# A change to a kernel

A Trainium2 kernel in raw Bass. Each change is traced through the code before it is run; then its result is given, and at the end why.

## The inputs

From the reference program:

~~~python
D_MODEL = 1024
BATCH = 1
SEQ = 2048
DEPTH = 1
CHUNK = 64
ROPE_THETA = 10000.0
EPS = 1e-6
NEG_INF = -1e30
ATT_HEAD_DIM = 64
ATT_WIDTH = D_MODEL // 2
ATT_HEADS = ATT_WIDTH // ATT_HEAD_DIM
ATT_KV_HEADS = ATT_HEADS // 4
ATT_GROUP = ATT_HEADS // ATT_KV_HEADS
KV_WIDTH = ATT_KV_HEADS * ATT_HEAD_DIM
WINDOW = 128
WINDOW_CHUNKS = WINDOW // CHUNK
WIN_KEYS = WINDOW_CHUNKS * CHUNK
HGRN_WIDTH = D_MODEL - ATT_WIDTH
HGRN_EXPAND = 128
HGRN_HEADS = HGRN_WIDTH // HGRN_EXPAND
HGRN_HEAD_K = HGRN_EXPAND
HGRN_HEAD_V = HGRN_WIDTH // HGRN_HEADS
D_MIX = ATT_WIDTH + HGRN_WIDTH
_IN_SIZES = (ATT_WIDTH, KV_WIDTH, KV_WIDTH, ATT_WIDTH,
             HGRN_WIDTH, HGRN_WIDTH, HGRN_WIDTH, HGRN_WIDTH)
P_IN = int(sum(_IN_SIZES))
SPLIT_POINTS = tuple(int(v) for v in np.cumsum(_IN_SIZES)[:-1])
kernel_name = "hybrid_swa_sink_hgrn2_block"
_drawn_inputs = setup_inputs
def setup_inputs(seed: int = 0) -> dict:
    key = jax.random.key(seed)
    ks = jax.random.split(key, 8)
    x = jax.random.normal(ks[0], (BATCH, SEQ, D_MODEL), jnp.float32)
    w_norm_pre = 1.0 + 0.01 * jax.random.normal(ks[1], (DEPTH, D_MODEL), jnp.float32)
    w_in = jax.random.normal(ks[2], (DEPTH, D_MODEL, P_IN), jnp.float32) * D_MODEL ** -0.5
    attn_sinks = 0.5 * jax.random.normal(ks[3], (DEPTH, ATT_HEADS), jnp.float32)
    hgrn_lb = 0.1 * jax.random.normal(ks[4], (DEPTH + 1, HGRN_WIDTH), jnp.float32)
    hgrn_norm = 1.0 + 0.01 * jax.random.normal(ks[5], (DEPTH, HGRN_HEAD_V), jnp.float32)
    w_out = jax.random.normal(ks[6], (DEPTH, D_MIX, D_MODEL), jnp.float32) * D_MIX ** -0.5
    w_norm_post = 1.0 + 0.01 * jax.random.normal(ks[7], (DEPTH, D_MODEL), jnp.float32)
    return {"x": x, "w_norm_pre": w_norm_pre, "w_in": w_in, "attn_sinks": attn_sinks,
            "hgrn_lb": hgrn_lb, "hgrn_norm": hgrn_norm, "w_out": w_out,
            "w_norm_post": w_norm_post}
def setup_inputs(seed=0):
    import zlib
    import numpy as np
    out = dict(_drawn_inputs(seed))
    spreads = {}
    factors = {'w_norm_pre': 3.397, 'attn_sinks': 64.0, 'hgrn_norm': 37.797, 'w_norm_post': 46.243}
    for name, (base, spread) in spreads.items():
        noise = np.random.default_rng([zlib.crc32(name.encode()), seed]).standard_normal(out[name].shape)
        drawn = base * np.exp(spread * noise) if base else spread * noise
        out[name] = __import__('jax').numpy.asarray(drawn.astype(out[name].dtype))
    for name, factor in factors.items():
        out[name] = (out[name] * factor).astype(out[name].dtype)
    return out
~~~

## The kernel

This version passes the check below. Parts that the changes do not touch are left out, as marked.

~~~python
import math
from contextlib import ExitStack
import numpy as np
import concourse.bass as bass
from concourse import mybir
FP32 = mybir.dt.float32
FP32R = mybir.dt.float32r
INT32 = mybir.dt.int32
ALU = mybir.AluOpType
ACT = mybir.ActivationFunctionType
AX = mybir.AxisListType
P = 128
SEQ, D_MODEL = 2048, 1024
N = 512
TILES = SEQ // N
KT = D_MODEL // P
CHUNK = 64
CHUNKS = N // CHUNK
PAIRS = N // P
HEADS = 4
QT = 4
EPS = 1e-6
NEG_INF = -1e30
SCALE = 0.125
ROPE_THETA = 10000.0
K_TILE, V_TILE = 0, 1
# ... lines 27 to 29 left out
WT = OUT0 + KT
ROPE_TILES = [K_TILE] + [Q0 + j for j in range(QT)]
RAW_SLOTS = 4
SPLIT_SLOT = [s for r in (4, 4, 4, 4, 4, 4, 4, 3, 3) for s in range(r)]
SPLIT_SLOT = SPLIT_SLOT * (TILES - 1) + [w % 4 for w in range(WT)]
assert len(SPLIT_SLOT) == TILES * WT and OUT0 == 26
SCORES0 = Z0 + 3
PAIR0 = H0 + 3
XSQ = [s for s in range(PAIR0 + 3, OUT0) if (s - 1 - H0) % 4 != 0][:KT]
MIXA = {SCORES0 + CHUNKS + 3: (0, 1), SCORES0 + CHUNKS + 4: (2, 3)}
H_PARTS = {OUT0 + 1: (0, 1, 2), OUT0 + 2: (3, 4, 5), OUT0 + 3: (6, 7)}
XSUM = 2
LAST = [(b, k) for ks in (range(KT - 2), range(KT - 2, KT)) for b in (0, 1) for k in ks] + [(b, k) for b in (2, 3) for k in range(KT)]
def forget(h):
    return H0 + 4 * h
def query(h):
    return H0 + 4 * h + 1
def value(h):
    return H0 + 4 * h + 2
def gate(h):
    return H0 + 4 * h + 3
def before(i):
    return next((j for j in range(i - 1, -1, -1) if SPLIT_SLOT[j] == SPLIT_SLOT[i]), None)
def split_at(s):
    return [w for w in (s + 2, s + 3) if w - s == (2 if w % WT in (0, 1, 2, 31, 32, 33) else 3)]
def splits(t, s):
    return [t * WT + w for w in split_at(s) if 2 < t * WT + w < FRESH]
LATE = 6
FRESH = WT + LATE
DVE_LOW = range(3, FRESH)
FIRST_SPLIT = 2
ENTRY = [(w, k - lag, part) for first, last in ((0, 4), (4, 6), (6, 8)) for w in (K_TILE, V_TILE)
         for k in range(first, last + 1) for lag, part in ((0, 0), (1, 1), (1, 2)) if first <= k - lag < last]
Y_POOL = (0, 2)
class Count:
    def __init__(self, sem, per_tile):
        self.sem, self.per_tile = sem, per_tile
    def start(self, engine):
        engine.sem_inc(self.sem, self.per_tile)
    def after(self, tile, i):
        assert -self.per_tile <= i < self.per_tile
        return tile * self.per_tile + (self.per_tile + i + 1)
def hybrid_block(nc, x, x_rows, weights, cos, sin, vectors, w_post, squares, out, kept):
    ctx = ExitStack()
    with ctx:
        def sb(name, shape, dt=FP32):
            return ctx.enter_context(nc.sbuf_tensor(name, [P] + shape, dt))
        def sem(name):
            return ctx.enter_context(nc.semaphore(name))
        x_in = sb("x_in", [KT, N])
        h_hi, h_lo = sb("h_hi", [KT, N], FP32R), sb("h_lo", [KT, N], FP32R)
        mix_hi, mix_lo = sb("mix_hi", [KT, N], FP32R), sb("mix_lo", [KT, N], FP32R)
        w_raw = sb("w_raw", [RAW_SLOTS, KT, P])
        w_hi, w_lo = (sb(n, [max(SPLIT_SLOT) + 1, KT, P], FP32R) for n in ("w_hi", "w_lo"))
        q_gate = sb("q_gate", [2 * QT, N])
        queries = q_gate[:, 0:QT, :].rearrange("p q n -> p (q n)").rearrange(
            "p (h c j n) -> p h c j n", h=2, c=CHUNKS, j=2)
        k_t = sb("k_t", [2, CHUNK + N])
        v_t = sb("v_t", [CHUNK + N])
        cos_t, sin_t = sb("cos_t", [N]), sb("sin_t", [N])
        f_a, f_b, f_c, f_d = (sb(f"f_{c}", [N]) for c in "abcd")
        g_a, g_b = sb("g_a", [N]), sb("g_b", [N])
        q_mid, k_mid = sb("q_mid", [N]), sb("k_mid", [N])
        v_r, z_r, h_mix = sb("v_r", [N]), sb("z_r", [N]), sb("h_mix", [N])
        probs = sb("probs", [2, 4, P])
        probs_t = sb("probs_t", [N])
        v_tok = sb("v_tok", [P])
# ... lines 97 to 105 left out
        ident = sq_in[:, 0, :]
# ... lines 107 to 119 left out
        top, s_max, s_sum, s_inv, sink_d = (s_stats[:, i, :] for i in range(5))
        o_sq, o_scale = v_r, v_r
        o_sq_hi, o_sq_lo = mix_hi[:, KT - 1, :], mix_lo[:, KT - 1, :]
        pair_state = h_mix[:, :].rearrange("p (q n) -> p q n", q=PAIRS)
        y_stats = sb("y_stats", [16])
        y_sq, y_bias, y_scale = y_stats[:, 0:8], y_stats[:, 8:12], y_stats[:, 12:16]
        eps = sb("eps", [1])
        bank = [ctx.enter_context(nc.psum_tensor(f"bank{i}", [P, N], FP32)) for i in range(8)]
        score_b, probs_b, att_b, tok_b, pair_b = bank[3:]
        def acc(w):
            return bank[w % 3]
        y_bank = (score_b, bank[2], bank[0], bank[1]), (probs_b, att_b, tok_b, pair_b)
        x_quarter = [sem(f"x_quarter{k}") for k in range(0, KT, 2)]
        tables_loaded, x_head = sem("tables_loaded"), sem("x_head")
        w_loaded = [sem(f"w_loaded{i}") for i in range(RAW_SLOTS)]
        w_saved = [sem(f"w_saved{i}") for i in range(max(SPLIT_SLOT) + 1)]
        w_ready = [sem(f"w_ready{i}") for i in range(max(SPLIT_SLOT) + 1)]
        res_loaded = sem("res_loaded")
        stored = [sem(f"stored{i}") for i in range(2)]
        def count(name, per_tile):
            return Count(sem(name), per_tile)
        tile_done = count("tile_done", WT - 2)
        x_summed, y_done = count("x_summed", 1), count("y_done", 8)
        scored, turned, weighed = (count(n, CHUNKS) for n in ("scored", "turned", "weighed"))
        k_turned, v_turned, a_done, u_done = (count(n, HEADS) for n in ("k_turned", "v_turned", "a_done", "u_done"))
        o_done, o_summed = count("o_done", HEADS), count("o_summed", HEADS)
        hi_split, swapped = count("hi_split", WT), count("swapped", len(ROPE_TILES))
        gate_ln, gate_sig = (count(n, QT + HEADS) for n in ("gate_ln", "gate_sig"))
        f_ln, f_sig, f_log, f_exp = (count(n, HEADS) for n in ("f_ln", "f_sig", "f_log", "f_exp"))
        p_exp, p_turned = count("p_exp", CHUNKS), count("p_turned", CHUNKS)
        k_ready, v_ready, o_squared, o_rstd = (count(n, HEADS) for n in ("k_ready", "v_ready", "o_squared", "o_rstd"))
        mixa_hi, mixh_hi = count("mixa_hi", QT), count("mixh_hi", HEADS)
        x_squared, h_hi_done = count("x_squared", KT), count("h_hi_done", KT)
        y_squared, x_rstd, y_rstd = count("y_squared", 8), count("x_rstd", 1), count("y_rstd", 4)
        act_step = count("act_step", 2 * (QT + HEADS) + 2 * HEADS + HEADS + 1 + 4)
        tile_read = count("tile_read", OUT0)
# ... lines 156 to 159 left out
        m_sub, p_inv, gated = (count(n, CHUNKS) for n in ("m_sub", "p_inv", "gated"))
# ... lines 161 to 174 left out
        def loaded(sems, uses, tile, i, n=1):
            return (sems, tile * (16 * n * uses) + 16 * n * (i + 1))
        def wait_raw(engine, i):
            engine.wait_ge(w_loaded[i % RAW_SLOTS], 16 * (i // RAW_SLOTS + 1))
        def uses(slot, start, end):
            return SPLIT_SLOT[start:end].count(slot)
        def wait_saved(engine, i):
            slot = SPLIT_SLOT[i]
            engine.wait_ge(w_saved[slot], 32 * uses(slot, LATE, min(i, FRESH)))
        def wait_slot(engine, i):
            if before(i) is None:
                return
            tile, v = divmod(before(i), WT)
            if v in (OUT0 + 3, WT - 1):
                engine.wait_ge(y_done.sem, y_done.after(tile, 3 if v == OUT0 + 3 else 7))
            else:
                engine.wait_ge(tile_done.sem, tile_done.after(tile, v - (v > OUT0 + 3)))
        def wait_split(engine, tile, w):
            slot, i = SPLIT_SLOT[tile * WT + w], tile * WT + w
            if i < FRESH:
                engine.wait_ge(lo_split.sem, lo_split.after(tile, w))
            else:
                engine.wait_ge(w_ready[slot], 32 * uses(slot, FRESH, i + 1))
        def chunk(c, n=1):
            return slice(c * CHUNK, (c + n) * CHUNK)
        def by_pair(ap):
            return ap.rearrange("p (q n) -> p q n", q=PAIRS)
        def pair(p):
            return slice(p * P, (p + 1) * P)
# ... lines 204 to 206 left out
            def load_x(tile, k):
                if k == 0:
                    sp.wait_ge(h_lo_done.sem, h_lo_done.after(tile - 1, -1))
                    sp.wait_ge(x_squared.sem, x_squared.after(tile - 1, -1))
                    sp.wait_ge(finished.sem, finished.after(tile - 2, -1))
                    sp.wait_ge(finished_pool.sem, finished_pool.after(tile - 2, -1))
                sp.dma_start(x_in[:, k:k + 2, :],
                             x[bass.ts(tile, P), k * N:(k + 2) * N].rearrange("p (k n) -> p k n", n=N)).then_inc(x_quarter[k // 2], 16)
            def load_raw(i):
                if i >= RAW_SLOTS:
                    sp.wait_ge(lo_split.sem, lo_split.after(0, 0) + i - RAW_SLOTS)
                w, slot = i % WT, i % RAW_SLOTS
                sp.dma_start(w_raw[:, slot, :, :],
                             weights[w * P:(w + 1) * P, :].rearrange("p (k m) -> p k m", k=KT)).then_inc(w_loaded[slot], 16)
            def save_split(i):
                w, slot = i % WT, SPLIT_SLOT[i]
                sp.wait_ge(lo_split.sem, lo_split.after(0, 0) + i)
                for part, rows in ((w_hi, kept[0]), (w_lo, kept[1])):
                    sp.dma_start(rows[w * P:(w + 1) * P, :].rearrange("p (k m) -> p k m", k=KT),
                                 part[:, slot, :, :].bitcast(FP32)).then_inc(w_saved[slot], 16)
            def load_split(tile, w):
                slot = SPLIT_SLOT[tile * WT + w]
                wait_slot(sp, tile * WT + w)
                wait_saved(sp, tile * WT + w)
                for part, rows in ((w_hi, kept[0]), (w_lo, kept[1])):
                    sp.dma_start(part[:, slot, :, :].bitcast(FP32),
                                 rows[w * P:(w + 1) * P, :].rearrange("p (k m) -> p k m", k=KT)).then_inc(w_ready[slot], 16)
            def load_tables(t):
                sp.wait_ge(roped.sem, roped.after(t - 1, -1))
                sp.dma_start(cos_t[:, :], cos[bass.ts(t, P), :]).then_inc(tables_loaded, 16)
                sp.dma_start(sin_t[:, :], sin[bass.ts(t, P), :]).then_inc(tables_loaded, 16)
            def load_residual(t, half):
                k = half * KT // 2
                if t + 1 < TILES:
                    sp.wait_ge(h_lo_done.sem, h_lo_done.after(t + 1, k + KT // 2 - 1))
                else:
                    sp.wait_ge(h_lo_done.sem, h_lo_done.after(t, -1))
                    sp.wait_ge(x_squared.sem, x_squared.after(t, -1))
                    sp.wait_ge(finished.sem, finished.after(t - 1, -1))
                    sp.wait_ge(finished_pool.sem, finished_pool.after(t - 1, -1))
                sp.dma_start(x_in[:, k:k + KT // 2, :].rearrange("p (b h) n -> p b (h n)", h=2),
                             x_rows[bass.ds(t * N + half * 2 * P, 2 * P), :].rearrange("(b p) f -> p b f", p=P)).then_inc(res_loaded, 16)
# ... lines 249 to 280 left out
                sp.dma_start(out[bass.ds((TILES - 1) * N + b * P, P), cols[0] * N:(cols[-1] + 1) * N].rearrange("p (h n) -> p h n", n=N),
                              q_gate[:, 2 * b + cols[0]:2 * b + cols[-1] + 1, :]).then_inc(stored[b // 2], 16)
            sp.wait_ge(stored[0], 32 * (TILES + 1))
            sp.wait_ge(stored[1], 48 * TILES + 32)
        @block.tensor
        def _(pe):
            for c in (tile_done, x_summed, y_done, scored, turned, weighed, k_turned, v_turned, a_done, u_done, o_done, o_summed):
                c.start(pe)
            def sum_x(tile):
                pe.wait_ge(y_read.sem, y_read.after(tile, -4))
                pe.wait_ge(x_added.sem, x_added.after(tile, KT - 2))
                pe.matmul(probs_b[:, :], ones, x_acc[:, :], start=True, stop=True).then_inc(x_summed.sem, 1)
            def products(t, w, m, last):
                k, part = m // 3, m % 3
                s = SPLIT_SLOT[t * WT + w]
                stationary, moving = ((w_hi, h_hi), (w_lo, h_hi), (w_hi, h_lo))[part]
                mm = pe.matmul(acc(w)[:, :], stationary[:, s, k, :], moving[:, k, :],
                               start=(m == 0), stop=(m == 3 * KT - 1), skip_group_check=True)
                if last:
                    mm.then_inc(tile_done.sem, 1)
            def out_product(t, half, k, b, part):
                w = OUT0 + 4 * half + k // 2
                mix, weight = ((mix_hi, w_hi), (mix_lo, w_hi), (mix_hi, w_lo))[part]
                mm = pe.matmul(y_bank[half][b][:, :], mix[:, k, b * P:(b + 1) * P],
                               weight[:, SPLIT_SLOT[t * WT + w], (k % 2) * 4:(k % 2) * 4 + 4, :].rearrange("p a m -> p (a m)"),
                               start=(k == 0 and part == 0), stop=(k == KT - 1 and part == 2), skip_group_check=True)
                if k == KT - 1 and part == 2:
                    mm.then_inc(y_done.sem, 1)
                return mm
            def scores(t, c):
                if c == 0:
                    pe.wait_ge(roped.sem, roped.after(t, QT))
                    pe.wait_ge(y_read.sem, y_read.after(t, -1))
                else:
                    pe.wait_ge(m_sub.sem, m_sub.after(t, c - 1))
                for b in range(4):
                    g, hp = b // 2, b % 2
                    mm = pe.matmul(score_b[:, pair(b)], queries[:, hp, c, :, :].rearrange("p j n -> p (j n)"),
                                   k_t[:, g, chunk(c, 2)], start=True, stop=True)
                mm.then_inc(scored.sem, 1)
            def turn(t, c):
                pe.wait_ge(gated.sem, gated.after(t, c - 1))
                pe.transpose(att_b[:, 2 * P:3 * P], v_t[:, chunk(c, 2)], ident)
                pe.wait_ge(p_normed.sem, p_normed.after(t, c))
                for b in range(4):
                    mm = pe.transpose(probs_b[:, pair(b)], probs[:, c % 2, b, :], ident)
                mm.then_inc(turned.sem, 1)
            def weigh(t, c):
                pe.wait_ge(p_turned.sem, p_turned.after(t, c))
                for g in range(2):
                    mm = pe.matmul(att_b[64 * g:64 * g + 64, 0:2 * P], v_tok[:, 64 * g:64 * g + 64],
                                   probs_t[:, 2 * P * g:2 * P * (g + 1)], start=True, stop=True)
                mm.then_inc(weighed.sem, 1)
            def head_turn(t, h):
                pe.wait_ge(k_mid_done.sem, k_mid_done.after(t, h))
                pe.wait_ge(o_rstd.sem, o_rstd.after(t, h - 1))
                for p in range(PAIRS):
                    mm = pe.transpose(tok_b[:, pair(p)], k_mid[:, pair(p)], ident)
                mm.then_inc(k_turned.sem, 1)
                pe.wait_ge(tile_read.sem, tile_read.after(t, value(h)))
                pe.wait_ge(o_gated.sem, o_gated.after(t, h - 1))
                for p in range(PAIRS):
                    mm = pe.transpose(pair_b[:, pair(p)], v_r[:, pair(p)], ident)
                mm.then_inc(v_turned.sem, 1)
            def head_products(t, h):
                pe.wait_ge(v_ready.sem, v_ready.after(t, h))
                for p in range(PAIRS):
                    mm = pe.matmul(pair_b[:, pair(p)], k_mid[:, pair(p)], q_mid[:, pair(p)], start=True, stop=True)
                mm.then_inc(a_done.sem, 1)
                pe.wait_ge(k_ready.sem, k_ready.after(t, h))
                for p in range(PAIRS):
                    mm = pe.matmul(tok_b[:, pair(p)], kv_tok[:, 0, pair(p)], kv_tok[:, 1, pair(p)], start=True, stop=True)
                mm.then_inc(u_done.sem, 1)
            def head_out(t, h):
                pe.wait_ge(a_masked.sem, a_masked.after(t, h))
                pe.wait_ge(state_done.sem, state_done.after(t, h))
                for p in range(PAIRS):
                    pe.matmul(pair_b[:, pair(p)], kv_tok[:, 1, pair(p)], a_t[:, pair(p)],
                              start=True, stop=False, skip_group_check=True)
                    mm = pe.matmul(pair_b[:, pair(p)], read_state[:, p, :], q_mid[:, pair(p)],
                                   start=False, stop=True, skip_group_check=True)
                mm.then_inc(o_done.sem, 1)
            def head_sum(t, h):
                pe.wait_ge(o_low.sem, o_low.after(t, h))
                pe.matmul(tok_b[:, :], ones_r[:, :], o_sq_hi, start=True, stop=False, skip_group_check=True)
                pe.matmul(tok_b[:, :], ones_r[:, :], o_sq_lo, start=False, stop=True,
                          skip_group_check=True).then_inc(o_summed.sem, 1)
            def between(t, w, m):
# ... lines 369 to 380 left out
                    if w == gate(h) + 1 and m == 8:
                        head_products(t, h)
                    if w == gate(h) + 2 and m == 10:
                        head_out(t, h)
                    if w == gate(h) + 3 and m == 18:
                        head_sum(t, h)
                if m == 12 and 1 <= c <= CHUNKS:
                    weigh(t, c - 1)
            pe.wait_ge(dve_setup, 1)
            for i in range(8):
                pe.matmul(tok_b[:, 0:P], ones, ones, start=True, stop=True)
            for t in range(TILES):
                if t == 0:
                    for w, k, part in ENTRY:
                        if k == 0 and part == 0:
                            pe.wait_ge(y_read.sem, y_read.after(0, (2, 3)[w] - 8))
                            pe.wait_ge(hi_split.sem, hi_split.after(0, w))
                        if k == 0 and part == 1:
                            wait_split(pe, 0, w)
# ... lines 400 to 434 left out
                if t + 1 < TILES:
                    for w in range(4):
# ... lines 437 to 441 left out
                        if w < 3:
                            mm.then_inc(tile_done.sem, 1)
                else:
                    for b, k in LAST:
                        if b == 0 and k % 2 == 0:
                            wait_split(pe, t, OUT0 + 4 + k // 2)
                        for part in range(3):
                            out_product(t, 1, k, b, part)
        @block.scalar
        def _(act):
            for c in (hi_split, swapped, gate_ln, gate_sig, f_ln, f_sig, f_log, f_exp, p_exp, p_turned, k_ready, v_ready,
                      o_squared, o_rstd, mixa_hi, mixh_hi, x_squared, h_hi_done, y_squared, x_rstd, y_rstd, act_step):
                c.start(act)
            act.preload_act_table_set("natural_log_exp_and_others")
            for i in range(2):
                act.dma_start(sq_in[:, i, :], squares[:, i * P:(i + 1) * P]).then_inc(stored[1], 16)
            links = [0]
            def then(tile, instruction):
                instruction.then_inc(act_step.sem, 1)
                act.wait_ge(act_step.sem, act_step.after(tile, links[0]))
                links[0] += 1
            def split_hi(i):
                wait_slot(act, i)
                wait_saved(act, i)
                wait_raw(act, i)
                act.activation(w_hi[:, SPLIT_SLOT[i], :, :], w_raw[:, i % RAW_SLOTS, :, :], ACT.Copy).then_inc(hi_split.sem, 1)
            def log1p_exp(tile, src, dst):
                then(tile, act.activation(dst, src, ACT.Abs))
                then(tile, act.activation(dst, dst, ACT.Exp, scale=-1.0))
                return act.activation(dst, dst, ACT.Ln, bias=1.0)
            def gate_first(t, i):
                act.wait_ge(tile_read.sem, tile_read.after(t, Z0 + i if i < QT else gate(i - QT)))
                act.wait_ge(gate_done.sem, gate_done.after(t, i - 1))
                log1p_exp(t, g_b[:, :], g_a[:, :]).then_inc(gate_ln.sem, 1)
            def gate_second(t, i):
                act.wait_ge(gate_arg.sem, gate_arg.after(t, i))
                act.activation(g_a[:, :], g_a[:, :], ACT.Exp).then_inc(gate_sig.sem, 1)
            def exp_scores(t, c):
                act.wait_ge(m_sub.sem, m_sub.after(t, c))
                act.activation(sink_d[:, :], sink_d[:, :], ACT.Exp, scale=SCALE)
                act.activation(probs[:, c % 2, :, :], probs[:, c % 2, :, :], ACT.Exp, scale=SCALE).then_inc(p_exp.sem, 1)
            def rstd(tile, src, dst, width, bias=eps[:, :]):
                then(tile, act.activation(dst, src, ACT.Ln, scale=1.0 / width, bias=bias))
                return act.activation(dst, dst, ACT.Exp, scale=-0.5)
            def square_x(tile, k):
                act.wait_ge(x_quarter[k // 2], 16 * (tile + 1))
                if k:
                    act.wait_ge(x_added.sem, x_added.after(tile, k - 2))
                dst = x_acc if k == 0 else x_sq
                act.activation(dst[:, :], x_in[:, k, :], ACT.Square).then_inc(x_squared.sem, 1)
            def round_h(tile, k):
                act.activation(h_hi[:, k, :], x_in[:, k, :], ACT.Copy, scale=w_pre[:, k:k + 1]).then_inc(h_hi_done.sem, 1)
            def square_y(t, half, b):
                i = 4 * half + b
                act.wait_ge(y_done.sem, y_done.after(t, i))
                act.wait_ge(y_squared.sem, y_squared.after(t, i - 1))
                act.activation(f_c[:, :], y_bank[half][b][:, :], ACT.Square, accum_out=y_sq[:, i:i + 1]).then_inc(y_squared.sem, 1)
# ... lines 499 to 514 left out
            for t in range(TILES):
                links[0] = 0
                for s in range(WT):
# ... lines 518 to 539 left out
                    if kind == 0:
                        act.wait_ge(tile_read.sem, tile_read.after(t, forget(h)))
                        log1p_exp(t, f_b[:, :], f_a[:, :]).then_inc(f_ln.sem, 1)
                    if kind == 1:
                        act.wait_ge(f_scan.sem, f_scan.after(t, h))
                        act.activation(f_b[:, :], f_c[:, :], ACT.Exp, scale=-1.0)
                        act.activation(to_mid[:, h % 2, :], g_mid[:, :], ACT.Exp)
                        act.activation(to_end[:, h % 2, :], by_pair(f_c[:, :])[:, :, P - 1], ACT.Exp)
                        act.activation(f_d[:, :], f_c[:, :], ACT.Exp).then_inc(f_exp.sem, 1)
                    if kind == 3:
                        gate_first(t, QT + h)
                    if 1 <= c <= CHUNKS:
                        act.wait_ge(turned.sem, turned.after(t, c - 1))
                        act.activation(v_tok[:, :], att_b[:, 2 * P:3 * P], ACT.Copy)
                        act.activation(probs_t[:, :], probs_b[:, :], ACT.Copy).then_inc(p_turned.sem, 1)
                    if 0 <= c < 3:
                        exp_scores(t, c)
                    if z is not None:
                        gate_second(t, z)
                    if kind == 0:
                        act.wait_ge(f_arg.sem, f_arg.after(t, h))
                        act.activation(f_a[:, :], f_a[:, :], ACT.Exp).then_inc(f_sig.sem, 1)
                    if kind == 3:
                        gate_second(t, QT + h)
# ... lines 564 to 574 left out
                    for head in range(HEADS):
                        if s == gate(head):
                            act.wait_ge(k_turned.sem, k_turned.after(t, head))
                            act.activation(kv_tok[:, 0, :], tok_b[:, :], ACT.Copy).then_inc(k_ready.sem, 1)
                            act.wait_ge(v_turned.sem, v_turned.after(t, head))
                            act.activation(kv_tok[:, 1, :], pair_b[:, :], ACT.Copy).then_inc(v_ready.sem, 1)
                        if s == gate(head) + 2:
                            act.wait_ge(o_done.sem, o_done.after(t, head))
                            act.activation(o_sq_hi, pair_b[:, :], ACT.Square)
                            act.activation(o_sq[:, :], pair_b[:, :], ACT.Square).then_inc(o_squared.sem, 1)
                        if s == gate(head) + 3:
                            act.wait_ge(o_summed.sem, o_summed.after(t, head))
                            rstd(t, tok_b[:, :], o_scale[:, :], P).then_inc(o_rstd.sem, 1)
                    for j in MIXA.get(s, ()):
                        act.wait_ge(gated.sem, gated.after(t, CHUNKS - 1))
                        act.activation(mix_hi[:, j, :], q_gate[:, QT + j, :], ACT.Copy).then_inc(mixa_hi.sem, 1)
                    if s in XSQ and t + 1 < TILES:
                        square_x(t + 1, XSQ.index(s))
                    if s == OUT0 + 4:
                        for b in range(4):
# ... lines 595 to 611 left out
        def _(dve):
# ... lines 613 to 616 left out
            def then(tile, instruction):
                instruction.then_inc(dve_step.sem, 1)
                dve.wait_ge(dve_step.sem, dve_step.after(tile, links[0]))
                links[0] += 1
            def low_h(tile, k):
                dve.wait_ge(h_hi_done.sem, h_hi_done.after(tile, k))
                dve.scalar_tensor_tensor(h_lo[:, k, :], x_in[:, k, :], w_pre[:, k:k + 1], h_hi[:, k, :],
                                         ALU.mult, ALU.subtract).then_inc(h_lo_done.sem, 1)
            def split_lo(i):
                dve.wait_ge(hi_split.sem, hi_split.after(0, 0) + i)
                if i in (DVE_LOW.start, DVE_LOW.stop):
                    dve.wait_ge(lo_split.sem, lo_split.after(0, 0) + i - 1)
                s = SPLIT_SLOT[i]
                dve.tensor_tensor(w_lo[:, s, :, :], w_raw[:, i % RAW_SLOTS, :, :], w_hi[:, s, :, :], ALU.subtract).then_inc(lo_split.sem, 1)
# ... lines 631 to 662 left out
            def per_chunk(ap):
                return ap.rearrange("p (c n) -> p c n", n=CHUNK)
            def rope_turn(t, r):
                a, b = ((f_a, f_b), (f_c, f_d))[r % 2]
                if r == 0:
# ... lines 668 to 670 left out
                    then(t, dve.tensor_tensor(sin_t[:, :], sin_t[:, :], x_scale[:, :], ALU.mult))
                dve.wait_ge(swapped.sem, swapped.after(t, r))
                dve.wait_ge(k_mid_done.sem, k_mid_done.after(t, -1))
                dve.tensor_tensor(a[:, :], acc(ROPE_TILES[r])[:, :], cos_t[:, :], ALU.mult).then_inc(tile_read.sem, 1)
                then(t, dve.tensor_tensor(b[:, :], b[:, :], sin_t[:, :], ALU.mult))
                if r == 0:
                    for g in range(2):
                        rows = slice(64 * g, 64 * g + 64)
                        last = dve.tensor_tensor(k_t[rows, g, CHUNK:], a[rows, :], b[rows, :], ALU.add)
                else:
                    dve.wait_ge(stored[0], t * 32 + 32)
                    last = dve.tensor_tensor(queries[:, (r - 1) // 2, :, (r - 1) % 2, :], per_chunk(a[:, :]),
                                             per_chunk(b[:, :]), ALU.add)
                last.then_inc(roped.sem, 1)
            def gate_scale(t, w, i):
                dve.wait_ge(tile_done.sem, tile_done.after(t, w))
                dve.wait_ge(gate_done.sem, gate_done.after(t, i - 1))
                dve.tensor_tensor(g_b[:, :], acc(w)[:, :], x_scale[:, :], ALU.mult).then_inc(tile_read.sem, 1)
            def gate_first(t, i):
                dve.wait_ge(gate_ln.sem, gate_ln.after(t, i))
                dve.scalar_tensor_tensor(g_a[:, :], g_b[:, :], 0.0, g_a[:, :], ALU.min, ALU.subtract).then_inc(gate_arg.sem, 1)
            def gate_second(t, i, dst):
                dve.wait_ge(gate_sig.sem, gate_sig.after(t, i))
                if i < QT:
                    dve.tensor_tensor(dst, g_b[:, :], g_a[:, :], ALU.mult).then_inc(gate_done.sem, 1)
                else:
                    dve.scalar_tensor_tensor(dst, g_b[:, :], w_head, g_a[:, :], ALU.mult, ALU.mult).then_inc(gate_done.sem, 1)
            def mask_head(t, h):
                dve.wait_ge(a_done.sem, a_done.after(t, h))
                dve.tensor_scalar(read_state[:, 0, :], carry[:, h, :], to_mid[:, h % 2, 0:1], None, ALU.mult)
                dve.copy_predicated(by_pair(a_t[:, :]), causal.unsqueeze(1).broadcast_to([P, PAIRS, P]),
                                    by_pair(pair_b[:, :])).then_inc(a_masked.sem, 1)
            def carry_head(t, h):
# ... lines 704 to 707 left out
                for p in range(1, PAIRS):
# ... lines 709 to 712 left out
                    if p == PAIRS - 1:
                        last.then_inc(state_done.sem, 1)
                    then(t, follows)
                dve.tensor_scalar(carry[:, h, :], pair_state[:, PAIRS - 1, :], to_end[:, h % 2, PAIRS - 1:], None, ALU.mult)
            def gate_head(t, h):
                dve.wait_ge(gate_done.sem, gate_done.after(t, QT + h))
                dve.wait_ge(o_squared.sem, o_squared.after(t, h))
                dve.tensor_tensor(h_mix[:, :], pair_b[:, :], z_r[:, :], ALU.mult).then_inc(o_gated.sem, 1)
            def mix_head(t, h):
                dve.wait_ge(o_rstd.sem, o_rstd.after(t, h))
                dve.wait_ge(o_gated.sem, o_gated.after(t, h))
                dve.tensor_tensor(h_mix[:, :], h_mix[:, :], o_scale[:, :], ALU.mult).then_inc(head_mixed.sem, 1)
            def softmax_first(t, c):
                pr = probs[:, c % 2, :, :]
                src = score_b[:, :].rearrange("p (b m) -> p b m", b=4)
                dve.wait_ge(scored.sem, scored.after(t, c))
                if t == 0 and c == 0:
                    pr, src = pr[:, :, CHUNK:], src[:, :, CHUNK:]
                then(t, dve.reduce_max(top[:, :], src, axis=AX.X))
                then(t, dve.tensor_tensor(s_max[:, :], top[:, :], sink8[:, :], ALU.max))
                dve.tensor_tensor(sink_d[:, :], sink8[:, :], s_max[:, :], ALU.subtract)
                dve.tensor_tensor(pr, src, s_max[:, :].unsqueeze(2).broadcast_to(list(pr.shape)), ALU.subtract).then_inc(m_sub.sem, 1)
            def softmax_sums(t, c):
                dve.wait_ge(p_exp.sem, p_exp.after(t, c))
                dve.wait_ge(p_normed.sem, p_normed.after(t, c - 1))
                then(t, dve.reduce_sum(s_sum[:, :], probs[:, c % 2, :, :], axis=AX.X))
                then(t, dve.tensor_tensor(s_sum[:, :], s_sum[:, :], sink_d[:, :], ALU.add))
                dve.reciprocal(s_inv[:, :], s_sum[:, :]).then_inc(p_inv.sem, 1)
            def copy_y(t, half, b):
                dve.wait_ge(y_squared.sem, y_squared.after(t, 4 * half + b))
                dve.tensor_tensor(q_gate[:, 2 * b + half, :], y_bank[half][b][:, :], w_post_t[:, half, :], ALU.mult).then_inc(y_read.sem, 1)
            for t in range(TILES):
                links[0] = 0
                for s in range(WT):
# ... lines 747 to 800 left out
                    if kind == 0:
                        dve.wait_ge(f_sig.sem, f_sig.after(t, h_of))
                        then(t, dve.tensor_scalar(f_b[:, :], f_a[:, :], lb_rest[:, h_of:h_of + 1], lb[:, h_of:h_of + 1],
                                                  ALU.mult, ALU.add))
                        dve.tensor_scalar(f_a[:, :], f_b[:, :], -1.0, 1.0, ALU.mult, ALU.add).then_inc(f_gate.sem, 1)
                    if kind == 3:
                        gate_second(t, QT + h_of, z_r[:, :])
                    if 3 <= c < CHUNKS:
                        softmax_sums(t, c)
                    if 1 <= c <= CHUNKS:
                        gates = q_gate[:, QT:, chunk(c - 1)]
                        dve.wait_ge(weighed.sem, weighed.after(t, c - 1))
                        if c == 1:
                            dve.wait_ge(gate_done.sem, gate_done.after(t, QT - 1))
                        dve.tensor_tensor(gates, att_b[:, 0:2 * P].rearrange("p (j n) -> p j n", j=QT), gates,
                                          ALU.mult).then_inc(gated.sem, 1)
                        if c == CHUNKS:
                            dve.tensor_copy(k_t[:, :, 0:CHUNK], k_t[:, :, N:])
                            dve.tensor_copy(v_t[:, 0:CHUNK], v_t[:, N:])
                    if kind == 0:
                        dve.wait_ge(f_log.sem, f_log.after(t, h_of))
                        then(t, dve.tensor_tensor_scan(f_c[:, :], reset[:, :], f_b[:, :], 0.0, ALU.mult, ALU.add))
                        then(t, dve.tensor_copy(g_mid[:, :], by_pair(f_c[:, :])[:, :, CHUNK - 1]))
                        dve.tensor_tensor(by_pair(f_c[:, :]), by_pair(f_c[:, :]), g_mid[:, :].unsqueeze(2).broadcast_to([P, PAIRS, P]),
                                          ALU.subtract).then_inc(f_scan.sem, 1)
                    for i in splits(t, s):
                        if i in DVE_LOW:
# ... lines 828 to 843 left out
        def _(pool):
            for c in (lo_split, k_mid_done, o_low, p_normed, mixa_lo, mixh_lo, x_added,
                      y_scaled, finished_pool):
                c.start(pool)
            def split_lo(i):
                pool.wait_ge(hi_split.sem, hi_split.after(0, 0) + i)
                if i in (DVE_LOW.start, DVE_LOW.stop):
                    pool.wait_ge(lo_split.sem, lo_split.after(0, 0) + i - 1)
                s = SPLIT_SLOT[i]
                pool.tensor_tensor(w_lo[:, s, :, :], w_raw[:, i % RAW_SLOTS, :, :], w_hi[:, s, :, :], ALU.subtract).then_inc(lo_split.sem, 1)
            def norm_probs(t, c):
                pr = probs[:, c % 2, :, :]
                pool.wait_ge(p_inv.sem, p_inv.after(t, c))
                pool.tensor_tensor(pr, pr, s_inv[:, :].unsqueeze(2).broadcast_to([P, 4, P]), ALU.mult).then_inc(p_normed.sem, 1)
            def add_x(tile, k):
                pool.wait_ge(x_squared.sem, x_squared.after(tile, k))
                pool.wait_ge(x_added.sem, x_added.after(tile, k - 2))
                pool.tensor_tensor(x_acc[:, :], x_acc[:, :], x_sq[:, :], ALU.add).then_inc(x_added.sem, 1)
            pool.memset(carry[:, :, :], 0.0)
            pool.memset(k_t[:, :, :], 0.0)
            pool.memset(v_t[:, 0:CHUNK], 0.0)
            pool.memset(a_t[:, :], 0.0)
            pool.memset(probs[:, 0, :, 0:CHUNK], NEG_INF).then_inc(pool_setup, 1)
            pool.wait_ge(lo_split.sem, lo_split.after(0, 2))
            for t in range(TILES):
                for s in range(WT):
                    c = s - SCORES0
                    h_of, kind = divmod(s - 1 - H0, 4) if H0 < s <= OUT0 else (0, None)
                    if s - 1 in XSQ[1:] and t + 1 < TILES:
                        add_x(t + 1, XSQ.index(s - 1))
                    for j in MIXA.get(s - 1, ()):
                        pool.wait_ge(mixa_hi.sem, mixa_hi.after(t, j))
                        pool.tensor_tensor(mix_lo[:, j, :], q_gate[:, QT + j, :], mix_hi[:, j, :], ALU.subtract).then_inc(mixa_lo.sem, 1)
                    for h in range(HEADS):
                        if s == gate(h) + 3:
                            pool.wait_ge(o_squared.sem, o_squared.after(t, h))
                            pool.tensor_tensor(o_sq_lo, o_sq[:, :], o_sq_hi, ALU.subtract).then_inc(o_low.sem, 1)
                        if s == gate(h) + 5 and h < HEADS - 1:
                            pool.wait_ge(mixh_hi.sem, mixh_hi.after(t, h))
                            pool.tensor_tensor(mix_lo[:, QT + h, :], h_mix[:, :], mix_hi[:, QT + h, :],
                                               ALU.subtract).then_inc(mixh_lo.sem, 1)
                    if 0 <= c < 3:
                        norm_probs(t, c)
                    for i in splits(t, s):
                        if i not in DVE_LOW:
                            split_lo(i)
                    if 3 <= c < CHUNKS:
                        norm_probs(t, c)
                    if kind == 1:
                        pool.wait_ge(f_exp.sem, f_exp.after(t, h_of))
                        pool.wait_ge(a_done.sem, a_done.after(t, h_of - 1))
                        pool.tensor_tensor(k_mid[:, :], f_a[:, :], f_b[:, :], ALU.mult).then_inc(k_mid_done.sem, 1)
                pool.wait_ge(y_read.sem, y_read.after(t, 3))
                pool.wait_ge(res_loaded, t * 32 + 32)
                for b in Y_POOL:
                    y = q_gate[:, 2 * b, :]
                    pool.wait_ge(y_rstd.sem, y_rstd.after(t, b))
                    pool.tensor_tensor(y, y, y_scale[:, b:b + 1].broadcast_to([P, N]), ALU.mult).then_inc(y_scaled.sem, 1)
                    pool.wait_ge(y_scaled.sem, y_scaled.after(t, b // 2))
                    pool.tensor_tensor(y, y, x_in[:, 2 * b, :], ALU.add).then_inc(finished_pool.sem, 1)
# ... lines 904 to 913 left out
    rows = [w_out[head(0, j + QT * g)] for j in range(QT) for g in range(2)] + [w_out[512:]]
    rows = np.concatenate(rows, axis=0).reshape(4, 2, P, 2, N).transpose(3, 0, 2, 1, 4)
    return np.concatenate([columns.reshape(OUT0 * P, KT * P), rows.reshape(KT * P, KT * P)], axis=0)
def rope_tables():
    half = 32
    inv = np.float32(ROPE_THETA) ** (-np.arange(half, dtype=np.float32) / np.float32(half))
    angle = inv[:, None] * np.arange(SEQ, dtype=np.float32)[None, :]
    cos, sin = np.cos(angle), np.sin(angle)
    cos, sin = np.concatenate([cos] * 4, axis=0), np.concatenate([-sin, sin, -sin, sin], axis=0)
    tiled = lambda a: np.ascontiguousarray(a.reshape(P, TILES, N).transpose(1, 0, 2).reshape(TILES * P, N), dtype=np.float32)
    return tiled(cos), tiled(sin)
def kernel(x, w_norm_pre, w_in, attn_sinks, hgrn_lb, hgrn_norm, w_out, w_norm_post):
# ... lines 926 to 943 left out
    aps = [nc.dram_tensor(name, a.shape, FP32, kind="ExternalInput").ap() for name, a in arrays.items()]
    out = nc.dram_tensor("out", (SEQ, D_MODEL), FP32, kind="ExternalOutput").ap()
    kept = [nc.dram_tensor(f"kept_{part}", (WT * P, KT * P), FP32, kind="Internal").ap() for part in ("hi", "lo")]
# ... lines 947 to 950 left out
~~~

## The check

Each version is built for the chip and then run in the instruction-level simulator with its race detector on. The run must end, and the outputs must be finite and agree with the reference within bounds. A version can fail by a data race, a semaphore race, a deadlock, NaN or inf, wrong values, a read of memory that it has not written, or a refusal by the build. The simulator fills memory that was never written with NaN and refuses most reads of bytes that still belong to an earlier tile. The race detector takes semaphore waits and drains, with what follows from them, as order. Queue order serves between TensorE's matmuls and transposes, except in the row-tile case below; on another engine it does not order a compute instruction's write after an earlier compute instruction's read, whatever the distance. It also counts as data races, when nothing orders them, two engines on one PSUM bank and 32-partition quadrant, reads included; two matmuls from different row tiles of one tiling mode into one bank and quadrant; and two Pool instructions in which different Q7 cores both read or both write the same 16 partitions, the cores being counted from each operand's start partition. A wait on an engine's compute instruction covers its earlier compute instructions. Most reads of SBUF or PSUM bytes last written under another tensor's name are refused, padding included.

## Change 1, to the kernel above

~~~diff
--- before.py
+++ after.py
@@ -39,6 +39,7 @@
 MIXA = {SCORES0 + CHUNKS + 3: (0, 1), SCORES0 + CHUNKS + 4: (2, 3)}
 H_PARTS = {OUT0 + 1: (0, 1, 2), OUT0 + 2: (3, 4, 5), OUT0 + 3: (6, 7)}
 XSUM = 2
+WEIGH = 17
 LAST = [(b, k) for ks in (range(KT - 2), range(KT - 2, KT)) for b in (0, 1) for k in ks] + [(b, k) for b in (2, 3) for k in range(KT)]
 def forget(h):
     return H0 + 4 * h
@@ -84,7 +85,7 @@
         q_gate = sb("q_gate", [2 * QT, N])
         queries = q_gate[:, 0:QT, :].rearrange("p q n -> p (q n)").rearrange(
             "p (h c j n) -> p h c j n", h=2, c=CHUNKS, j=2)
-        k_t = sb("k_t", [2, CHUNK + N])
+        k_t = sb("k_t", [CHUNK + N])
         v_t = sb("v_t", [CHUNK + N])
         cos_t, sin_t = sb("cos_t", [N]), sb("sin_t", [N])
         f_a, f_b, f_c, f_d = (sb(f"f_{c}", [N]) for c in "abcd")
@@ -124,11 +125,13 @@
         y_stats = sb("y_stats", [16])
         y_sq, y_bias, y_scale = y_stats[:, 0:8], y_stats[:, 8:12], y_stats[:, 12:16]
         eps = sb("eps", [1])
-        bank = [ctx.enter_context(nc.psum_tensor(f"bank{i}", [P, N], FP32)) for i in range(8)]
-        score_b, probs_b, att_b, tok_b, pair_b = bank[3:]
+        bank = [ctx.enter_context(nc.psum_tensor(f"bank{i}", [P, N], FP32)) for i in range(6)]
+        probs_b, tok_b, pair_b = bank[3:]
+        score_b = ctx.enter_context(nc.psum_tensor("score_b", [P, 2, N], FP32))
+        att_o, att_v = score_b[:, 0, 2 * P:], score_b[:, 1, 2 * P:3 * P]
         def acc(w):
             return bank[w % 3]
-        y_bank = (score_b, bank[2], bank[0], bank[1]), (probs_b, att_b, tok_b, pair_b)
+        y_bank = (score_b[:, 0, :], bank[2], bank[0], bank[1]), (probs_b, score_b[:, 1, :], tok_b, pair_b)
         x_quarter = [sem(f"x_quarter{k}") for k in range(0, KT, 2)]
         tables_loaded, x_head = sem("tables_loaded"), sem("x_head")
         w_loaded = [sem(f"w_loaded{i}") for i in range(RAW_SLOTS)]
@@ -140,13 +143,13 @@
             return Count(sem(name), per_tile)
         tile_done = count("tile_done", WT - 2)
         x_summed, y_done = count("x_summed", 1), count("y_done", 8)
-        scored, turned, weighed = (count(n, CHUNKS) for n in ("scored", "turned", "weighed"))
+        scored, turned, weighed, v_tok_turned = (count(n, CHUNKS) for n in ("scored", "turned", "weighed", "v_tok_turned"))
         k_turned, v_turned, a_done, u_done = (count(n, HEADS) for n in ("k_turned", "v_turned", "a_done", "u_done"))
         o_done, o_summed = count("o_done", HEADS), count("o_summed", HEADS)
         hi_split, swapped = count("hi_split", WT), count("swapped", len(ROPE_TILES))
         gate_ln, gate_sig = (count(n, QT + HEADS) for n in ("gate_ln", "gate_sig"))
         f_ln, f_sig, f_log, f_exp = (count(n, HEADS) for n in ("f_ln", "f_sig", "f_log", "f_exp"))
-        p_exp, p_turned = count("p_exp", CHUNKS), count("p_turned", CHUNKS)
+        p_exp, p_turned, v_tok_ready = (count(n, CHUNKS) for n in ("p_exp", "p_turned", "v_tok_ready"))
         k_ready, v_ready, o_squared, o_rstd = (count(n, HEADS) for n in ("k_ready", "v_ready", "o_squared", "o_rstd"))
         mixa_hi, mixh_hi = count("mixa_hi", QT), count("mixh_hi", HEADS)
         x_squared, h_hi_done = count("x_squared", KT), count("h_hi_done", KT)
@@ -284,7 +287,7 @@
             sp.wait_ge(stored[1], 48 * TILES + 32)
         @block.tensor
         def _(pe):
-            for c in (tile_done, x_summed, y_done, scored, turned, weighed, k_turned, v_turned, a_done, u_done, o_done, o_summed):
+            for c in (tile_done, x_summed, y_done, scored, turned, weighed, v_tok_turned, k_turned, v_turned, a_done, u_done, o_done, o_summed):
                 c.start(pe)
             def sum_x(tile):
                 pe.wait_ge(y_read.sem, y_read.after(tile, -4))
@@ -312,25 +315,28 @@
                     pe.wait_ge(roped.sem, roped.after(t, QT))
                     pe.wait_ge(y_read.sem, y_read.after(t, -1))
                 else:
-                    pe.wait_ge(m_sub.sem, m_sub.after(t, c - 1))
-                for b in range(4):
-                    g, hp = b // 2, b % 2
-                    mm = pe.matmul(score_b[:, pair(b)], queries[:, hp, c, :, :].rearrange("p j n -> p (j n)"),
-                                   k_t[:, g, chunk(c, 2)], start=True, stop=True)
+                    pe.wait_ge(v_tok_ready.sem, v_tok_ready.after(t, c - 1))
+                    pe.wait_ge(gated.sem, gated.after(t, c - 2))
+                for hp in range(2):
+                    for g in range(2):
+                        half = slice(64 * g, 64 * g + 64)
+                        mm = pe.matmul(score_b[:, g, pair(hp)], queries[half, hp, c, :, :].rearrange("p j n -> p (j n)"),
+                                       k_t[half, chunk(c, 2)], start=True, stop=True)
                 mm.then_inc(scored.sem, 1)
             def turn(t, c):
-                pe.wait_ge(gated.sem, gated.after(t, c - 1))
-                pe.transpose(att_b[:, 2 * P:3 * P], v_t[:, chunk(c, 2)], ident)
                 pe.wait_ge(p_normed.sem, p_normed.after(t, c))
                 for b in range(4):
                     mm = pe.transpose(probs_b[:, pair(b)], probs[:, c % 2, b, :], ident)
                 mm.then_inc(turned.sem, 1)
             def weigh(t, c):
                 pe.wait_ge(p_turned.sem, p_turned.after(t, c))
+                pe.wait_ge(v_tok_ready.sem, v_tok_ready.after(t, c))
                 for g in range(2):
-                    mm = pe.matmul(att_b[64 * g:64 * g + 64, 0:2 * P], v_tok[:, 64 * g:64 * g + 64],
+                    mm = pe.matmul(att_o[64 * g:64 * g + 64, :], v_tok[:, 64 * g:64 * g + 64],
                                    probs_t[:, 2 * P * g:2 * P * (g + 1)], start=True, stop=True)
                 mm.then_inc(weighed.sem, 1)
+            def turn_values(t, c):
+                pe.transpose(att_v, v_t[:, chunk(c, 2)], ident).then_inc(v_tok_turned.sem, 1)
             def head_turn(t, h):
                 pe.wait_ge(k_mid_done.sem, k_mid_done.after(t, h))
                 pe.wait_ge(o_rstd.sem, o_rstd.after(t, h - 1))
@@ -384,8 +390,13 @@
                         head_out(t, h)
                     if w == gate(h) + 3 and m == 18:
                         head_sum(t, h)
-                if m == 12 and 1 <= c <= CHUNKS:
-                    weigh(t, c - 1)
+                if m == WEIGH:
+                    if 0 <= c < CHUNKS:
+                        pe.wait_ge(m_sub.sem, m_sub.after(t, c))
+                    if 1 <= c <= CHUNKS:
+                        weigh(t, c - 1)
+                    if 0 <= c < CHUNKS:
+                        turn_values(t, c)
             pe.wait_ge(dve_setup, 1)
             for i in range(8):
                 pe.matmul(tok_b[:, 0:P], ones, ones, start=True, stop=True)
@@ -449,7 +460,7 @@
                             out_product(t, 1, k, b, part)
         @block.scalar
         def _(act):
-            for c in (hi_split, swapped, gate_ln, gate_sig, f_ln, f_sig, f_log, f_exp, p_exp, p_turned, k_ready, v_ready,
+            for c in (hi_split, swapped, gate_ln, gate_sig, f_ln, f_sig, f_log, f_exp, p_exp, p_turned, v_tok_ready, k_ready, v_ready,
                       o_squared, o_rstd, mixa_hi, mixh_hi, x_squared, h_hi_done, y_squared, x_rstd, y_rstd, act_step):
                 c.start(act)
             act.preload_act_table_set("natural_log_exp_and_others")
@@ -550,7 +561,6 @@
                         gate_first(t, QT + h)
                     if 1 <= c <= CHUNKS:
                         act.wait_ge(turned.sem, turned.after(t, c - 1))
-                        act.activation(v_tok[:, :], att_b[:, 2 * P:3 * P], ACT.Copy)
                         act.activation(probs_t[:, :], probs_b[:, :], ACT.Copy).then_inc(p_turned.sem, 1)
                     if 0 <= c < 3:
                         exp_scores(t, c)
@@ -585,6 +595,9 @@
                         if s == gate(head) + 3:
                             act.wait_ge(o_summed.sem, o_summed.after(t, head))
                             rstd(t, tok_b[:, :], o_scale[:, :], P).then_inc(o_rstd.sem, 1)
+                    if 0 <= c < CHUNKS:
+                        act.wait_ge(v_tok_turned.sem, v_tok_turned.after(t, c))
+                        act.activation(v_tok[:, :], att_v, ACT.Copy).then_inc(v_tok_ready.sem, 1)
                     for j in MIXA.get(s, ()):
                         act.wait_ge(gated.sem, gated.after(t, CHUNKS - 1))
                         act.activation(mix_hi[:, j, :], q_gate[:, QT + j, :], ACT.Copy).then_inc(mixa_hi.sem, 1)
@@ -674,9 +687,7 @@
                 dve.tensor_tensor(a[:, :], acc(ROPE_TILES[r])[:, :], cos_t[:, :], ALU.mult).then_inc(tile_read.sem, 1)
                 then(t, dve.tensor_tensor(b[:, :], b[:, :], sin_t[:, :], ALU.mult))
                 if r == 0:
-                    for g in range(2):
-                        rows = slice(64 * g, 64 * g + 64)
-                        last = dve.tensor_tensor(k_t[rows, g, CHUNK:], a[rows, :], b[rows, :], ALU.add)
+                    last = dve.tensor_tensor(k_t[:, CHUNK:], a[:, :], b[:, :], ALU.add)
                 else:
                     dve.wait_ge(stored[0], t * 32 + 32)
                     last = dve.tensor_tensor(queries[:, (r - 1) // 2, :, (r - 1) % 2, :], per_chunk(a[:, :]),
@@ -723,15 +734,16 @@
                 dve.wait_ge(o_gated.sem, o_gated.after(t, h))
                 dve.tensor_tensor(h_mix[:, :], h_mix[:, :], o_scale[:, :], ALU.mult).then_inc(head_mixed.sem, 1)
             def softmax_first(t, c):
-                pr = probs[:, c % 2, :, :]
-                src = score_b[:, :].rearrange("p (b m) -> p b m", b=4)
+                pr = probs[:, c % 2, :, :].rearrange("p (g h) m -> p g h m", g=2)
+                src = score_b[:, :, 0:2 * P].rearrange("p g (h m) -> p g h m", h=2)
                 dve.wait_ge(scored.sem, scored.after(t, c))
                 if t == 0 and c == 0:
-                    pr, src = pr[:, :, CHUNK:], src[:, :, CHUNK:]
-                then(t, dve.reduce_max(top[:, :], src, axis=AX.X))
+                    pr, src = pr[:, :, :, CHUNK:], src[:, :, :, CHUNK:]
+                then(t, dve.reduce_max(top[:, :].rearrange("p (g h) -> p g h", g=2), src, axis=AX.X))
                 then(t, dve.tensor_tensor(s_max[:, :], top[:, :], sink8[:, :], ALU.max))
                 dve.tensor_tensor(sink_d[:, :], sink8[:, :], s_max[:, :], ALU.subtract)
-                dve.tensor_tensor(pr, src, s_max[:, :].unsqueeze(2).broadcast_to(list(pr.shape)), ALU.subtract).then_inc(m_sub.sem, 1)
+                dve.tensor_tensor(pr, src, s_max[:, :].rearrange("p (g h) -> p g h", g=2).unsqueeze(3).broadcast_to(list(pr.shape)),
+                                  ALU.subtract).then_inc(m_sub.sem, 1)
             def softmax_sums(t, c):
                 dve.wait_ge(p_exp.sem, p_exp.after(t, c))
                 dve.wait_ge(p_normed.sem, p_normed.after(t, c - 1))
@@ -812,10 +824,10 @@
                         dve.wait_ge(weighed.sem, weighed.after(t, c - 1))
                         if c == 1:
                             dve.wait_ge(gate_done.sem, gate_done.after(t, QT - 1))
-                        dve.tensor_tensor(gates, att_b[:, 0:2 * P].rearrange("p (j n) -> p j n", j=QT), gates,
+                        dve.tensor_tensor(gates, att_o.rearrange("p (j n) -> p j n", j=QT), gates,
                                           ALU.mult).then_inc(gated.sem, 1)
                         if c == CHUNKS:
-                            dve.tensor_copy(k_t[:, :, 0:CHUNK], k_t[:, :, N:])
+                            dve.tensor_copy(k_t[:, 0:CHUNK], k_t[:, N:])
                             dve.tensor_copy(v_t[:, 0:CHUNK], v_t[:, N:])
                     if kind == 0:
                         dve.wait_ge(f_log.sem, f_log.after(t, h_of))
@@ -860,7 +872,7 @@
                 pool.wait_ge(x_added.sem, x_added.after(tile, k - 2))
                 pool.tensor_tensor(x_acc[:, :], x_acc[:, :], x_sq[:, :], ALU.add).then_inc(x_added.sem, 1)
             pool.memset(carry[:, :, :], 0.0)
-            pool.memset(k_t[:, :, :], 0.0)
+            pool.memset(k_t[:, 0:CHUNK], 0.0)
             pool.memset(v_t[:, 0:CHUNK], 0.0)
             pool.memset(a_t[:, :], 0.0)
             pool.memset(probs[:, 0, :, 0:CHUNK], NEG_INF).then_inc(pool_setup, 1)
~~~

### Trace

1. The hunks, in order.
 - `WEIGH = 17` is added.
 - `k_t` goes from [2, 576] to [576].
 - PSUM: six single banks plus `score_b` [P, 2, N]. `att_o` is columns 256:512 of its half 0, and `att_v` is columns 256:384 of its half 1. `y_bank` uses the two halves.
 - New counts `v_tok_turned` (PE) and `v_tok_ready` (ACT), 8 per tile.
 - `scores` contracts 64 rows and has new waits. `turn` loses its `gated` wait and the V transpose. `weigh` gets an extra wait. `turn_values` is new.
 - `between` at m == 17: `m_sub` wait, weigh, turn_values.
 - ACT: the `v_tok` copy moves to after the head work.
 - DVE: one K rope write, 4-D softmax views, `att_o` read, `k_t` carry copy.
 - Pool: smaller `k_t` memset.

2. PSUM space. Six banks of 2 KiB plus 4 KiB make 16 KiB, exactly eight banks. `bank[3:]` now has three items, matching `probs_b, tok_b, pair_b = bank[3:]`. `score_b` follows six whole banks, so half 0 is bank 6 and half 1 is bank 7. Every matmul output stays in one half: 128 columns for scores, 256 for `att_o`, 128 for `att_v`.

3. Are the scores the same numbers? The old `k_t[:, g]` held K only on rows 64g..64g+63 and zeros elsewhere. The new matmul takes only those rows of both operands, so the dropped terms were zero. Both operands start at partition 0 or 64. Old block b was g*2 + hp. The new layout is half g, `pair(hp)`, read as `p g h m` and written to probs as `(g h)`. The order is identical.

4. Row tiles. The sequence is (hp0,g0) rows 0 bank 6, (hp0,g1) rows 64 bank 7, (hp1,g0) bank 6, (hp1,g1) bank 7. Can two row tiles meet in one bank? Bank 6 gets only rows 0..63 and bank 7 only rows 64..127, so no pair matches. `weigh`, the transposes and the y products contract over 128 rows, which is another tiling mode. `scored` rides on the last matmul only. The Trainium skill's TensorE page says concurrent tiles' matmuls complete in program order and that one increment on the last is sound.

5. Bank 6 through a middle trip, c = 4. `scores(4)` writes columns 0:256 after `gated.after(t, 2)`. DVE reads in `softmax_first(4)` and raises `m_sub`. PE at m 17 waits for `m_sub(4)`, then `weigh(3)` writes columns 256:512. DVE waits for `weighed(3)`, reads `att_o` and raises `gated(3)`. `scores(5)` waits for `gated.after(t, 3)`. Each engine change has a semaphore between.

6. Bank 7, same trip. `scores(4)` waits for `v_tok_ready(3)`, so ACT's earlier read has ended. DVE reads both halves. `turn_values(4)` follows the `m_sub(4)` wait. ACT reads after `v_tok_turned(4)`, and `scores(5)` waits for `v_tok_ready(4)`. ACT and DVE reads of bank 7 are separated by that chain too.

7. First trip. At c = 0, `scores` waits for `y_read.after(t, -1)`, the last y copy, which covers both halves. At c = 1, `gated.after(0, -1)` is 8, met by DVE's start value; `v_tok_ready.after(0, 0)` is 9. At t = 1 the previous `gated(7)` read precedes the y copies on DVE, so the y_read wait covers it.

8. Last trip. At c = 8 PE runs only `weigh(t, 7)`, after `p_turned(7)` and `v_tok_ready(7)`. The y product into bank 6 needs mix data made after `gated(7)`. The y product into bank 7 comes after PE's waits on `m_sub(7)` and `v_tok_ready(7)`.

9. `v_tok` has one buffer. Could ACT overwrite it while `weigh(c-1)` reads? PE issues `weigh(t, c - 1)` before `turn_values(t, c)`, and ACT waits for the latter; a wait covers earlier instructions. For c = 0 of the next tile, `weigh(t,7)` is earlier still. `weigh(c)` in the next step waits for `v_tok_ready(c)`.

10. What did removing `gated` from `turn` take away? It ordered ACT's read of `probs_b` for c-1 before the transposes of c. That read raises `p_turned(c-1)`, for which PE waits in `weigh(c-1)`. With `turn(c)` issued after that, in its later step, the order remains. The exact m of `turn` and `scores` is in the left-out part of `between`. The reverse overwrite, `probs_t` against `weigh(c-1)`, rests on the same order.

11. `scores(c)` also lost its own `m_sub(c-1)` wait. PE made that wait at m 17 of the previous step. DVE's reuse of `s_max` and `sink_d` after `scored(c)` is therefore still ordered. The `probs[c % 2]` rewrite follows DVE's `weighed(c-2)` wait, which covers `turn(c-2)`.

12. Deadlock by the new `m_sub(c)` wait before weigh. DVE's `gated(c-1)` waits for `weighed(c-1)`; does `softmax_first(c)` come before it? For c ≥ 3 the printed `softmax_sums(t, c)` precedes the gated block and needs `p_exp(c)`, hence `m_sub(c)`. For c < 3 those DVE lines are left out; Pool and ACT handle these chunks earlier in the step.

13. OUT0 = 26 gives H0 = 10 and SCORES0 = 9. Step 16 is c = 7 and also gate(0)+3. PE waits for `m_sub(7)` at m 17, then does `head_sum(0)` at m 18. Could DVE wait for `o_rstd(0)` first? ACT's exponential of chunk 7 waits for `m_sub(7)`; if it sits in the left-out lines before the head block, such an order would already have been a cycle. On ACT, `o_summed(0)` precedes `v_tok_turned(7)`, and PE can serve m 17 then m 18 without either. At step 13, `k_turned(0)` needs nothing behind the new ACT wait.

14. ACT at step c waits for `v_tok_turned(c)`. PE needs `p_turned(c-1)`, issued earlier in that ACT step, `v_tok_ready(c-1)`, from the previous step, and `m_sub(c)`, which needs only `scored(c)` and DVE's earlier work. No printed line closes a cycle. Whether `between` is called with m = 17 is in left-out lines; the printed values 8, 10, 12 and 18 do not decide it.

15. `k_t` and `v_t` contents. At t = 0, c = 0 the keys are columns 0:128: 0:64 from Pool's memset, 64:128 from the rope add on all 128 partitions. Columns from 64 up no longer need zeros. The carry copy moves 512:576 to 0:64 after `weighed(7)`, and that covers both `scores(7)` and `turn_values(7)`.

16. Operands. The softmax views have three free dims (2, 2, 128, or 64 for the first chunk) over PSUM and SBUF. The skill's page on DVE operands gives `s3s3d3_tt` three 3-D patterns, and its advanced details page allows one instruction to read several PSUM banks. Only one tensor input is PSUM. `reduce_max` writes [P, 2, 2] over `top`. `att_v` is fp32 and is read by ACT.

17. Semaphores. `v_tok_turned` is started and raised by PE, `v_tok_ready` by ACT; each is monotonic with one producer.

18. Weighing. The riskiest new access is `weigh(c-1)` writing bank 6 beside DVE's softmax read. `pe.wait_ge(m_sub.sem, m_sub.after(t, c))` closes it, with `gated.after(t, c - 2)` closing the other direction. Deadlock through unseen placement in `between` is the main remaining doubt. The forecast is that the version should pass.

Verdict before the run: it passes the check (chance of passing: 83 in 100).

### Result

The version failed with a data race.

~~~text
PsumBankConflict: PSUM bank conflict (core 0): PE WRITE(score_b) and the earlier DVE READ(score_b) both use PSUM bank 6, partitions 0-31, and nothing orders them: the earlier instruction is DVE instruction #172 and engine PE is only synchronized with DVE instructions through #171.
Prior Instruction I-7464 : DVE TensorTensor wait:S[weighed]>=15 out=[dt.float32@q_gate_set+2432:[[4096, 128], [512, 4], [1, 64]]] in=[dt.float32@score_b_set+256:[[1024, 128], [1, 256]], dt.float32@q_gate_set+2432:[[4096, 128], [512, 4], [1, 64]]] op=AluOpType.mult  update:S[gated]++1
Current Instruction I-1384 :  PE Matmult wait:S[v_tok_ready]>=16 out=[dt.float32@score_b_set+256:[[1024, 64], [1, 256]]] in=[dt.float32@probs_t_set:[[512, 128], [1, 256]], dt.float32@v_tok_set:[[128, 128], [1, 64]]] start_tensor_calc=True stop_tensor_calc=True tile_size=(128, 64) tile_position=(0, 0) 
~~~

## Trying a fix

The message's PE `Matmult`, waiting for `v_tok_ready` >= 16, is the first product of `weigh(0, 7)`: with 8 per tile, `after(0, 7)` is 16. It writes `att_o`, bank 6. DVE #172, waiting for `weighed` >= 15, is the `att_o` read that raises `gated(6)`. PE is ordered with DVE only through #171. In middle trips the gap is covered twice: `scores(c)` waits for `gated(c-2)`, and the `m_sub(c)` wait precedes `weigh(c-1)`. At c = 8 neither exists, so `p_turned(7)` and `v_tok_ready(7)` alone guard the write, and neither follows `gated(6)`. Step 8 accepted these two. The line that set it off is the removal of `gated.after(t, c - 1)` from `turn`, which ordered `weigh(7)` after `gated(6)`. A repair must supply that order before the write; inside `weigh` it guards every chunk at the instruction that needs it, and `turn` stays free of it.

~~~diff
--- before.py
+++ after.py
@@ -332,4 +332,5 @@
                 pe.wait_ge(p_turned.sem, p_turned.after(t, c))
                 pe.wait_ge(v_tok_ready.sem, v_tok_ready.after(t, c))
+                pe.wait_ge(gated.sem, gated.after(t, c - 1))
                 for g in range(2):
                     mm = pe.matmul(att_o[64 * g:64 * g + 64, :], v_tok[:, 64 * g:64 * g + 64],
~~~

`weigh(7)` now starts after DVE has finished reading the products of chunk 6. The new wait cannot close a cycle: `gated(6)` needs `weighed(6)`, which PE raised a step earlier, and DVE's `softmax_sums(7)`, already needed for `p_turned(7)`. For chunks up to 6 `scores(c+1)` already waited for the same count, and at chunk 0 of tile 0 the start value 8 meets it. The left-out lines before the y products could still hide a second conflict on banks 6 or 7. Chance of passing: 88 in 100.

The patched version passed the check.

The run confirms that the `gated` wait in `weigh` orders the last write to `att_o`; it also shows no second fault behind the first, though the patched version was not run on a chip. The patch cures the fault. For chunks 0 to 6 the wait repeats that of `scores(c+1)`, so it adds order only for chunk 7. In the try, `m_sub(c)` is raised after DVE's wait for `scored(c)`, and that follows the wait of `scores(c)` for `gated(c-2)`. The `m_sub(c)` wait therefore covers the `att_o` read too, wherever `softmax_first` is called.

## Why change 1 failed

The deciding rule, from the check and the message, is that two engines on one bank and quadrant need an order, whatever columns they touch. Here the columns are also the same: `weigh(7)` overwrites columns 256:512 of bank 6, which DVE reads for `gated(6)`. The Trainium skill's PSUM page says overlapping accesses raise `PSUM_COLLISION` and spoil data, so the result on a chip can be wrong. Whether these two overlap in time was not run.

The trace in hindsight. Step 8 went wrong: "At c = 8 PE runs only `weigh(t, 7)`, after `p_turned(7)` and `v_tok_ready(7)`." It listed the two waits and did not ask which one orders DVE's read for `gated(6)`. Step 5 had traced a middle trip, where `scores(4)` waits on `gated.after(t, 2)` and PE waits for `m_sub(4)`; at c = 8 neither kind of wait is made.

Step 10 asked what the removed `gated` wait had ordered, but considered only `probs_b` and `probs_t`, not `att_o`. Step 18 then named `m_sub` and `gated.after(t, c - 2)` as closing the `weigh` access, without the trailing trip.

The printed DVE loop shows `softmax_sums(t, c)` before the block that raises `gated(c - 1)`. So `p_turned(7)` covers DVE only up to `p_inv(7)`, which comes before the read.

To carry over. When a wait that ran in every trip is removed and waits in code that runs only in some trips take its place, redo the order of each access that it covered for the first and last trips as well. In each such trip, follow the remaining waits to the exact instruction that they cover.
